# A change to a kernel

A Trainium2 kernel in Tile. Each change is traced through the code before it is run; then its result is given, and at the end why.

## The inputs

From the reference program:

~~~python
D_MODEL = 1024
BATCH = 1
SEQ = 512
DEPTH = 1
CHUNK = 64
N_MEM = 256
EPS = 1e-6
NEG_INF = -1e30
N_NORMS = 6
BRANCH_DIM = D_MODEL // 2
N_BRANCH = 3
HEAD_DIM = 64
A_Q_HEADS = BRANCH_DIM // HEAD_DIM
A_KV_HEADS = 2
A_GROUP = A_Q_HEADS // A_KV_HEADS
A_Q_DIM = A_Q_HEADS * HEAD_DIM
A_KV_DIM = A_KV_HEADS * HEAD_DIM
WINDOW = 128
WINDOW_CHUNKS = WINDOW // CHUNK
ATT_BLOCK = 128
SGU_CHUNK = 128
SGU_GROUPS = 4
SGU_DIM = BRANCH_DIM
SGU_GROUP_DIM = SGU_DIM // SGU_GROUPS
POOL_WINDOWS = (2, 4, 8, 16)
POOL_GROUPS = 4
POOL_DIM = BRANCH_DIM
POOL_GROUP_DIM = POOL_DIM // POOL_GROUPS
IN_SIZES = (A_Q_DIM, A_KV_DIM, A_KV_DIM, SGU_DIM, SGU_DIM, POOL_DIM, N_BRANCH * D_MODEL)
IN_DIM = A_Q_DIM + 2 * A_KV_DIM + 2 * SGU_DIM + POOL_DIM + N_BRANCH * D_MODEL
MEM_HEADS = 4
MEM_HEAD_DIM = 128
MEM_DIM = MEM_HEADS * MEM_HEAD_DIM
D_FF = 4 * D_MODEL
kernel_name = "hybrid_gated_parallel_streaming_trunk"
_drawn_inputs = setup_inputs
def setup_inputs(seed: int = 0) -> dict:
    key = jax.random.key(seed)
    ks = jax.random.split(key, 20)
    f32 = jnp.float32
    def dense(k, shape, fan_in):
        return jax.random.normal(k, shape, f32) * (fan_in ** -0.5)
    return {
        "x": jax.random.normal(ks[0], (BATCH, SEQ, D_MODEL), f32),
        "mem": jax.random.normal(ks[1], (BATCH, N_MEM, D_MODEL), f32),
        "g_norm": 1.0 + 0.1 * jax.random.normal(ks[2], (DEPTH, N_NORMS, D_MODEL), f32),
        "g_mem": 1.0 + 0.1 * jax.random.normal(ks[3], (DEPTH, D_MODEL), f32),
        "w_in": dense(ks[4], (DEPTH, D_MODEL, IN_DIM), D_MODEL),
        "attn_sinks": 0.5 * jax.random.normal(ks[5], (DEPTH, A_Q_HEADS), f32),
        "w_spatial": dense(ks[6], (DEPTH, SGU_GROUPS, SGU_CHUNK, SGU_CHUNK), SGU_CHUNK),
        "b_spatial": 1.0 + 0.1 * jax.random.normal(ks[7], (DEPTH, SGU_GROUPS, SGU_CHUNK), f32),
        "g_sgu": 1.0 + 0.1 * jax.random.normal(ks[8], (DEPTH, SGU_DIM), f32),
        "w_pool": dense(ks[9], (DEPTH, POOL_GROUPS, POOL_GROUP_DIM, POOL_GROUP_DIM), POOL_GROUP_DIM),
        "pool_scale": 1.0 + 0.1 * jax.random.normal(ks[10], (DEPTH, POOL_DIM), f32),
        "w_branch": dense(ks[11], (DEPTH, N_BRANCH, BRANCH_DIM, D_MODEL), BRANCH_DIM),
        "w_out": dense(ks[12], (DEPTH, D_MODEL, D_MODEL), D_MODEL),
        "w_q_mem": dense(ks[13], (DEPTH, D_MODEL, MEM_DIM), D_MODEL),
        "w_kv_mem": dense(ks[14], (DEPTH, D_MODEL, 2 * MEM_DIM), D_MODEL),
        "w_o_mem": dense(ks[15], (DEPTH, MEM_DIM, D_MODEL), MEM_DIM),
        "w_up": dense(ks[16], (DEPTH, D_MODEL, D_FF), D_MODEL),
        "w_down": dense(ks[17], (DEPTH, D_FF, D_MODEL), D_FF),
    }
def setup_inputs(seed=0):
    import zlib
    import numpy as np
    out = dict(_drawn_inputs(seed))
    spreads = {}
    factors = {'attn_sinks': 23.983}
    for name, (base, spread) in spreads.items():
        noise = np.random.default_rng([zlib.crc32(name.encode()), seed]).standard_normal(out[name].shape)
        drawn = base * np.exp(spread * noise) if base else spread * noise
        out[name] = __import__('jax').numpy.asarray(drawn.astype(out[name].dtype))
    for name, factor in factors.items():
        out[name] = (out[name] * factor).astype(out[name].dtype)
    return out
~~~

## The kernel

This version passes the check below.

~~~python
import math
from contextlib import ExitStack
import numpy as np
import concourse.bass as bass
import concourse.tile as tile
from concourse import mybir
from concourse._compat import with_exitstack
F32 = mybir.dt.float32
F32R = mybir.dt.float32r
AF = mybir.ActivationFunctionType
ALU = mybir.AluOpType
AX = mybir.AxisListType
P = 128
D = 1024
S = 512
NT = S // P
KD = D // P
HALF = 256
M = 256
EPS = 1e-6
NEG = -8e30
NSLOT, NHALF, NBIG = 29, 9, 8
NRING, NMORE = 6, 2
WARM = 8
LAG = 2
FILL0 = 2
AHEAD = 4
UPK, UP0 = 4, 6
NPAIR = 4
T_Q = 0
T_K = T_Q + 4
T_V = T_K + 1
T_SV = T_V + 1
T_SU = T_SV + 4
T_PC = T_SU + 4
T_GATE = T_PC + 4
T_BR = T_GATE + 24
T_OUT = T_BR + 12
T_QM = T_OUT + 8
T_KM = T_QM + 4
T_VM = T_KM + 4
T_OM = T_VM + 4
T_UP = T_OM + 4
T_DN = T_UP + 32
START = (T_K, T_V, T_Q)
N_W = T_DN + 32
C_ID, C_MA, C_M0, C_RC = 0, 128, 384, 640
C_N = 656
V_G, V_GM, V_PS = 0, 48, 56
V_N = 60
@with_exitstack
def trunk(ctx: ExitStack, tc: tile.TileContext, xT, memT, wst, cst, vec, rows, wsp, wpl, out):
    nc = tc.nc
    per = ctx.enter_context(tc.tile_pool(name="per", bufs=1))
    wp = ctx.enter_context(tc.tile_pool(name="wp", bufs=1))
    sl = ctx.enter_context(tc.tile_pool(name="sl", bufs=1))
    pp = ctx.enter_context(tc.tile_pool(name="pp", bufs=8, space=bass.MemoryType.PSUM))
    cs = per.tile([P, C_N], F32, name="cs")
    vc = per.tile([P, V_N], F32, name="vc")
    ident = cs[:, C_ID:C_ID + P]
    ones = per.tile([P, 1], F32, name="ones")
    mhalf = per.tile([P, 4], F32, name="mhalf")
    nc.vector.memset(ones, 1.0)
    nc.vector.memset(mhalf, -0.5)
    def slot(name, dt=F32, shape=None):
        return sl.tile(shape or [P, S], dt, name=name, tag="slot", bufs=NSLOT)
    late = []
    def half(name):
        return late[0].tile([P, HALF], F32, name=name, tag="half", bufs=NHALF)
    def tiny(name):
        return sl.tile([P, 4], F32, name=name, tag=name, bufs=3)
    def pair(name, shape=None):
        return slot(name + "h", F32R, shape), slot(name + "l", F32R, shape)
    def pair_of(pool, name):
        return tuple(pool.tile([P, S], F32R, name=name + z, tag="act", bufs=2 * KD) for z in "hl")
    def bank(name="ps"):
        return pp.tile([P, 512], F32, name=name, tag="ps")
    keep = tc.keep_in_program_order
    def mm(*args, **kw):
        keep(nc.tensor.matmul(*args, **kw))
    def turn(o, i):
        keep(nc.tensor.transpose(o, i, ident))
    wdma = {}
    nparts = [0]
    def parts_of(name, shape=None):
        nparts[0] += 1
        pool, n = (late[0], NMORE) if late and nparts[0] % 4 == 0 else (wp, NRING)
        return tuple(pool.tile(shape or [P, 1024], F32R, name=f"w{c}{name}", tag=f"w{c}", bufs=n) for c in ("hi", "lo"))
    def wraw(i):
        return wp.tile([P, 1024], F32, name=f"wraw{i}", tag="wraw", bufs=2)
    def wtiles(i):
        return wraw(i), *parts_of(i)
    def wtile(i, fence=()):
        raw, hi, lo = wtiles(i)
        wdma[i] = nc.sync.dma_start(raw, wst[i]).ins
        with ExitStack() as c:
            for ins in fence:
                c.enter_context(tc.issue_after(ins))
            split(hi, lo, raw)
        return hi, lo
    def after(i, dst, src):
        with tc.issue_after(wdma[i]):
            nc.sync.dma_start(dst, src)
    def free(ins):
        return ins
    def split(hi, lo, src, order=free):
        return (order(nc.scalar.copy(hi, src)).ins,
                order(nc.vector.tensor_tensor(lo, src, hi.bitcast(F32), op=ALU.subtract)).ins)
    def split_scaled(hi, lo, src, g, order=free):
        order(nc.scalar.activation(hi, src, AF.Identity, scale=g))
        order(nc.vector.scalar_tensor_tensor(lo, src, g, hi.bitcast(F32), op0=ALU.mult, op1=ALU.subtract))
    def mm3(o, a, b, first, last):
        mm(o, lhsT=a[0], rhs=b[0], start=first, stop=False)
        mm(o, lhsT=a[0], rhs=b[1], start=False, stop=False)
        mm(o, lhsT=a[1], rhs=b[0], start=False, stop=last)
    def blk(w, j, n=P):
        return tuple(z[:, j * n:(j + 1) * n] for z in w)
    def cut(act, lo, hi):
        return tuple(z[:, lo:hi] for z in act)
    def halfcut(hf):
        return hf * HALF, (hf + 1) * HALF
    def gemm(w, act, j0, nk, ps, lo=0, hi=S):
        for k in range(nk):
            mm3(ps, blk(w, j0 + k), cut(act[k], lo, hi), k == 0, k == nk - 1)
    def sqacc(sacc, src, first, n, eng=None, order=free):
        if first:
            order(nc.scalar.activation(sacc, src, AF.Square))
        else:
            sq = half("sq") if n == HALF else slot("sq")
            order(nc.scalar.activation(sq, src, AF.Square))
            order((eng or nc.vector).tensor_tensor(sacc, sacc, sq, op=ALU.add))
    class Rstd:
        def __init__(self, sacc, n, dim=D):
            self.t = n // P
            ps = bank()
            for i in range(self.t):
                mm(ps[:, i:i + 1], lhsT=sacc[:, i * P:(i + 1) * P], rhs=ones, start=True, stop=True)
            ms, self.rs = tiny("ms"), sl.tile([P, 4], F32, name="rs", tag="rs", bufs=4)
            nc.vector.tensor_scalar(ms[:, :self.t], ps[:, :self.t], 1.0 / dim, EPS, op0=ALU.mult, op1=ALU.add)
            nc.gpsimd.tensor_tensor(self.rs[:, :self.t], ms[:, :self.t], mhalf[:, :self.t], op=ALU.pow)
        def spread(self):
            ps = bank()
            for i in range(self.t):
                mm(ps[:, i * P:(i + 1) * P], lhsT=self.rs[:, i:i + 1].broadcast_to([P, P]), rhs=ident,
                   start=True, stop=True)
            return ps[:, :self.t * P]
        def copied(self):
            n = self.t * P
            t = half("rb") if n == HALF else slot("rb")
            self.end = nc.vector.tensor_copy(t, self.spread()).ins
            return t
    with ExitStack() as c1:
        a = c1.enter_context(tc.tile_pool(name="a", bufs=1))
        def whole(name, dt=F32, shape=None):
            return a.tile(shape or [P, 4, HALF], dt, name=name, tag="s", bufs=8)
        rows2 = [a.tile([P, 2, S], F32, name=f"xr{i}", tag="wq", bufs=4) for i in range(4)]
        prob = {0: whole("s0")}
        warm, ps = slot("warm"), bank()
        nc.vector.memset(warm, 0.0)
        nc.scalar.activation(warm[:, P:2 * P], warm[:, :P], AF.Identity)
        for _ in range(WARM):
            mm(ps[:, :P], lhsT=warm[:, :P], rhs=warm[:, :P], start=True, stop=True)
        x0 = [slot(f"x0_{k}") for k in range(KD)]
        xg = [pair(f"xg{k}") for k in range(KD)]
        sink = a.tile([P, 8], F32, name="sink", tag="sink")
        nc.sync.dma_start(vc, vec)
        raw = {i: wtiles(START[i]) for i in range(3)}
        order = [("x", 0), ("w", 0, 0), ("w", 1, 0), ("x", 1), ("x", 2), ("x", 3), ("w", 0, 1), ("w", 1, 1), ("x", 4),
                 ("x", 5), ("x", 6), ("x", 7)]
        for o in order:
            if o[0] == "x":
                nc.sync.dma_start(x0[o[1]], xT[o[1] * P:(o[1] + 1) * P, :])
            else:
                c = slice(o[2] * 512, (o[2] + 1) * 512)
                nc.sync.dma_start(raw[o[1]][0][:, c], wst[START[o[1]], :, c])
        nc.sync.dma_start(raw[2][0], wst[START[2]])
        nc.sync.dma_start(cs, cst)
        nc.sync.dma_start(sink, rows[0:1, 0:8].broadcast_to([P, 8]))
        for o in order:
            if o[0] == "x":
                split_scaled(*xg[o[1]], x0[o[1]], vc[:, V_G + o[1]:V_G + o[1] + 1], keep)
            else:
                c = slice(o[2] * 512, (o[2] + 1) * 512)
                r, h, l = raw[o[1]]
                split(h[:, c], l[:, c], r[:, c], keep)
        sacc = slot("sacc")
        for k in range(KD):
            if k == 3:
                split(*raw[2][1:], raw[2][0], keep)
            sqacc(sacc, x0[k], k == 0, S, order=keep)
        def block(i, w=None, fence=()):
            ps = bank()
            gemm(w or wtile(i, fence), xg, 0, KD, ps)
            return ps
        def scaled(ps, name):
            t = slot(name)
            nc.vector.tensor_tensor(t, ps, rb0, op=ALU.mult)
            return t
        pk, pv = bank(), bank()
        for k in range(KD):
            for ps, w in ((pk, raw[0][1:]), (pv, raw[1][1:])):
                mm3(ps, blk(w, k), xg[k], k == 0, k == KD - 1)
        pq = [block(T_Q, raw[2][1:])]
        r0 = Rstd(sacc, S)
        pq.append(block(T_Q + 1))
        rb0 = r0.copied()
        vs = scaled(pv, "vs")
        def slot1(name, dt=F32, shape=None):
            return a.tile(shape or [P, S], dt, name=name, tag="slot1", bufs=4)
        kk = slot1("kh", F32R), slot1("kl", F32R)
        split(*kk, scaled(pk, "ks"))
        vh, vl = (slot1(z, F32R, [P, NT, P]) for z in ("vh", "vl"))
        q = []
        for b in range(4):
            if b > 1:
                pq.append(block(T_Q + b))
            q.append(pair(f"q{b}"))
            qend = split(*q[b], scaled(pq[b], f"qs{b}"))
        def quad(name, dt=F32R):
            return a.tile([P, 4, S], dt, name=name, tag="y", bufs=4)
        yah, yal = quad("yah"), quad("yal")
        nsink = a.tile([P, 8], F32, name="nsink", tag="nsink")
        with tc.issue_after(r0.end):
            nc.vector.tensor_scalar_mul(nsink, sink, -1.0)
        units = [(n, h) for n in range(NT) for h in range(2)]
        ptr, exps, ends, stats, maxed = {}, [], {}, {}, {}
        raws = {}
        def products(n):
            ks = max(n - 1, 0) * P
            ps = {(h, bp): bank() for bp in range(2) for h in range(2)}
            for b in range(4):
                for x, y, z in ((0, 0, 0), (0, 1, 1), (1, 0, 2)):
                    for h in range(2):
                        r = slice(h * 64, (h + 1) * 64)
                        mm(ps[h, b // 2][:, b % 2 * 256:(b % 2 + 1) * 256], lhsT=q[b][x][r, n * P:(n + 1) * P],
                           rhs=kk[y][r, ks:ks + 256], start=z == 0, stop=z == 2)
            for h in range(2):
                raws[2 * n + h] = [ps[h, bp] for bp in range(2)]
        def scores(i):
            n, h = units[i]
            mo = C_MA if n else C_M0
            mask = cs[:, mo:mo + 256].unsqueeze(1).broadcast_to([P, 2, 256])
            if i:
                prob[i] = whole(f"s{i}")
            mx, ng, es, den, rd = (tiny(z) for z in ("mx", "ng", "es", "den", "rd"))
            for bp in range(2):
                nc.vector.tensor_tensor(prob[i][:, 2 * bp:2 * bp + 2, :], raws[i][bp].rearrange("p (j k) -> p j k", j=2),
                                        mask, op=ALU.add)
            nc.vector.tensor_reduce(mx, prob[i], op=ALU.max, axis=AX.X)
            sk = sink[:, 4 * h:4 * h + 4]
            nc.vector.scalar_tensor_tensor(ng, mx, -0.125, nsink[:, 4 * h:4 * h + 4], op0=ALU.mult, op1=ALU.min)
            maxed[i] = nc.vector.tensor_tensor(es, sk, ng, op=ALU.add).ins
            for b in range(4):
                z = prob[i][:, b, :]
                nc.scalar.activation(z, z, AF.Exp, bias=ng[:, b:b + 1], scale=0.125, accum_out=den[:, b:b + 1])
            exps.append(nc.scalar.activation(es, es, AF.Exp).ins)
            stats[i] = es, den, rd
        def normalised(i):
            es, den, rd = stats[i]
            nc.vector.tensor_tensor(den, den, es, op=ALU.add)
            nc.vector.reciprocal(rd, den)
            for b in range(4):
                z = prob[i][:, b, :]
                nc.scalar.activation(z, z, AF.Identity, scale=rd[:, b:b + 1])
        def turned(i):
            n, h = units[i]
            ptr[i] = tuple(whole(f"t{i}{z}", F32R, [P, 2, S]) for z in "hl")
            for kb in range(2 if n else 1):
                pt = bank()
                for b in range(4):
                    turn(pt[:, b * P:(b + 1) * P], prob[i][:, b, kb * P:(kb + 1) * P])
                ends[i] = split(*(z[:, kb, :] for z in ptr[i]), pt)
        def mixed(i):
            n, h = units[i]
            r = slice(h * 64, (h + 1) * 64)
            ks = max(n - 1, 0)
            po = bank()
            nb = 2 if n else 1
            for kb in range(nb):
                mm3(po, (vh[:, ks + kb, :], vl[:, ks + kb, :]), tuple(z[:, kb, :] for z in ptr[i]), kb == 0, kb == nb - 1)
            po4 = po[r].rearrange("p (b i) -> p b i", b=4)
            split(yah[r, :, n * P:(n + 1) * P], yal[r, :, n * P:(n + 1) * P], po4)
        def fence(j):
            i = j - FILL0 - AHEAD
            if i >= 0:
                return exps[min(i, len(exps) - 1)], maxed[min(i, len(exps) - 1)]
            return qend if j > 1 else (r0.end,)
        ssv = a.tile([P, NT], F32, name="ssv", tag="ssv")
        vn, wsv = [], []
        def vgate(t):
            if not wsv:
                wsv.extend(wtile(T_SV + i, fence(8 + i)) for i in range(4))
            ps = bank()
            for k in range(KD):
                mm3(ps, cut(xg[k], t * P, (t + 1) * P), blk(wsv[k // 2], k % 2, 512), k == 0, k == KD - 1)
            vn.append(ps)
        def vgelu(t):
            gv = slot1(f"gv{t}")
            nc.scalar.activation(gv, vn[t], AF.Gelu_apprx_tanh, scale=r0.rs[:, t:t + 1])
            nc.scalar.activation(slot("sq"), gv, AF.Square, accum_out=ssv[:, t:t + 1])
            vn[t] = gv
        c, u = quad("c", F32), quad("u", F32)
        def into(z, g, i, j):
            nc.vector.tensor_tensor(z[:, g, :], block(i, None, fence(j)), rb0, op=ALU.mult)
        def window(g):
            w = 2 << g
            cg = cur = c[:, g, :]
            step = 1
            while step < w:
                nx = slot(f"c{g}_{step}")
                nc.vector.tensor_tensor(nx[:, step:], cur[:, step:], cur[:, :S - step], op=ALU.add)
                nc.scalar.copy(nx[:, :step], cur[:, :step])
                cur = nx
                step *= 2
            nc.vector.tensor_tensor(cur[:, :w], cur[:, :w], cs[:, C_RC:C_RC + w], op=ALU.mult)
            nc.vector.tensor_tensor(cg[:, :w], cur[:, :w], cg[:, :w], op=ALU.subtract)
            nc.vector.scalar_tensor_tensor(cg[:, w:], cur[:, w:], 1.0 / w, cg[:, w:], op0=ALU.mult, op1=ALU.subtract)
        fill = [lambda g=g: into(c, g, T_PC + g, g) for g in range(4)] + [
            lambda g=g: into(u, g, T_SU + g, 4 + g) for g in range(4)] + [lambda t=t: vgate(t) for t in range(NT)]
        for i in range(len(units) + LAG):
            if i == 0:
                for _ in range(FILL0):
                    fill.pop(0)()
            if i < len(units):
                if i % 2 == 0:
                    products(i // 2)
                scores(i)
            if 1 <= i <= len(units):
                normalised(i - 1)
            if i >= LAG:
                turned(i - LAG)
            fill.pop(0)()
            if i == 0:
                pt = bank()
                for n in range(NT):
                    turn(pt[:, n * P:(n + 1) * P], vs[:, n * P:(n + 1) * P])
                split(vh, vl, pt.rearrange("p (n c) -> p n c", n=NT))
            if i >= LAG:
                mixed(i - LAG)
            if 3 <= i < 7:
                window(i - 3)
            if i == 5:
                for j in range(4):
                    after(T_SU + 3, rows2[j], xT[2 * j * P:2 * (j + 1) * P, :].rearrange("(j p) s -> p j s", p=P))
        with tc.issue_after(exps[-1]):
            for t in range(NT):
                vgelu(t)
            for g in range(4):
                nc.scalar.activation(u[:, g, :], u[:, g, :], AF.Gelu_apprx_tanh)
        bsp, gsg = slot("bsp", F32, [P, 4, P]), slot("gsg")
        wsT, wpool = slot("wsT", F32, [P, 4, P]), slot("wpool", F32, [P, 4, P])
        after(T_SV, gsg, rows[0:1, 520:1032].broadcast_to([P, 512]))
        after(T_SV, wsT, wsp)
        after(T_SV, bsp.rearrange("p g i -> p (g i)"), rows[0:1, 8:520].broadcast_to([P, 512]))
        after(T_SV, wpool, wpl)
        nc.gpsimd.memset(wsT[64:128, :, 0:64], 0.0)
        msv, rsv = tiny("msv"), tiny("rsv")
        nc.vector.tensor_scalar(msv, ssv, 1.0 / 512, EPS, op0=ALU.mult, op1=ALU.add)
        nc.gpsimd.tensor_tensor(rsv, msv, mhalf, op=ALU.pow)
        def sub(o, p, q):
            nc.vector.tensor_tensor(o, p, q, op=ALU.subtract)
        def add(o, p, q):
            nc.vector.tensor_tensor(o, p, q, op=ALU.add)
        def mul(o, p, q):
            nc.vector.tensor_tensor(o, p, q, op=ALU.mult)
        def each(y):
            return [tuple(z[:, b, :] for z in y) for b in range(4)]
        ys = {0: each((yah, yal))}
        ncr = a.tile([P, NT], F32, name="nrs", tag="nrs")
        nc.vector.tensor_scalar_mul(ncr, r0.rs, -1.0)
        xs = {i: tuple(whole(f"x{i}{z}", F32R) for z in "hl") for i in (5, 7, 6, 3)}
        def quarters(j):
            lo, hi = rows2[j], rows2[2 + j]
            with tc.issue_after(exps[-1]):
                for i in range(2):
                    for r, k in ((lo, 2 * j + i), (hi, 4 + 2 * j + i)):
                        nc.scalar.activation(r[:, i, :], r[:, i, :], AF.Identity, scale=vc[:, V_G + k:V_G + k + 1])
            a0, a1, b0, b1 = lo[:, :, :HALF], lo[:, :, HALF:], hi[:, :, :HALF], hi[:, :, HALF:]
            def cast(i, src, sign=None):
                h, l = (z[:, 2 * j:2 * j + 2, :] for z in xs[i])
                if sign:
                    split_scaled(h, l, src, sign)
                else:
                    split(h, l, src)
            sub(b1, b1, a1)
            cast(5, b1)
            sub(a1, a0, a1)
            cast(7, a1)
            add(a0, a0, b1)
            cast(6, a0, -1.0)
            sub(b0, a0, b0)
            cast(3, b0)
        def block_of(i, j, tb):
            t = slice(tb * P, (tb + 1) * P)
            if i in xs:
                return tuple(z[:, j, t] for z in xs[i])
            hf, k = {1: (0, j), 2: (0, 4 + j), 4: (1, 4 + j)}[i]
            return tuple(z[:, hf * HALF + tb * P:hf * HALF + (tb + 1) * P] for z in xg[k])
        wq, sg, acc, pss = {}, {}, {}, {}
        def quarter(n, ab, of="wq"):
            got = []
            for pp in range(2):
                t = (a.tile([P, 1024], F32, name=f"wq{ab}", tag="wq", bufs=4) if of == "wq" else wraw(f"q{ab}"))
                nc.sync.dma_start(t, wst[T_GATE + 8 * n + 2 * ab + pp])
                got.append(t)
            return got
        def gathered(n):
            wq[0], wq[1] = quarter(n, 0), quarter(n, 1)
        def plus(q, n, ab):
            for pp in range(2):
                nc.gpsimd.dma_start(q[pp], wst[T_GATE + 8 * n + 2 * ab + pp], accum_op=ALU.add)
        def gready(n, i):
            if i == 1:
                src = wq[0]
            if i == 5:
                for pp in range(2):
                    add(wq[0][pp], wq[0][pp], wq[1][pp])
                src = wq[0]
            if i == 2:
                src = wq[2] = quarter(n, 2, "raw")
            if i == 6:
                src = wq[0]
            if i == 7:
                src = wq[1]
            if i == 4:
                for pp in range(2):
                    add(wq[0][pp], wq[0][pp], wq[2][pp])
                src = wq[0]
            if i == 3:
                src = quarter(n, 3, "raw")
            ws = []
            for pp in range(2):
                w = parts_of(f"g{i}")
                split(*w, src[pp])
                ws.append(w)
            if i == 5:
                plus(wq[0], n, 3)
                plus(wq[1], n, 3)
            if i == 4 and n < 2:
                gathered(n + 1)
            return ws
        GROUP = {1: "y", 6: "y", 7: "y", 4: "y", 5: "z", 3: "z", 2: "x"}
        AT = {1: (0, 0), 2: (0, 0), 6: (0, 1), 3: (0, 1), 7: (1, 1), 4: (1, 0)}
        def gproduct(n, i, ws):
            for tb in range(2):
                g = GROUP[i]
                if i in (1, 5, 2):
                    pss[g, tb] = bank()
                ps = pss[g, tb]
                for j in range(4):
                    x1, w1 = block_of(i, j, tb), cut(ws[j // 2], j % 2 * 512, j % 2 * 512 + 512)
                    for z, (p1, q1) in enumerate(((0, 0), (0, 1), (1, 0))):
                        mm(ps, lhsT=x1[p1], rhs=w1[q1], start=i in (1, 5, 2) and j == 0 and z == 0,
                           stop=j == 3 and z == 2, skip_group_check=i not in (1, 5, 2))
                if i == 5:
                    continue
                hf, cc = AT[i]
                t = 2 * hf + tb
                if i in (1, 6, 7, 4):
                    sg[t, cc] = (slot1 if cc == hf else slot)(f"g{t}{cc}")
                z = sg[t, cc]
                if i in (1, 6, 7):
                    nc.scalar.copy(z, ps)
                if i == 2:
                    add(z, z, ps)
                if i == 7:
                    add(z, z, pss["z", tb])
                if i == 3:
                    add(z, z, ps)
                if i in (2, 3, 4, 7):
                    nc.scalar.activation(z, ps if i == 4 else z, AF.Sigmoid, scale=(ncr if cc else r0.rs)[:, t:t + 1])
                    if n == 0:
                        mul(acc[t, cc], acc[t, cc], z)
        def bunit(n, cc, t, ws):
            ps = bank()
            for b in range(4):
                mm3(ps, cut(ys[n][b], t * P, (t + 1) * P), cut(ws[b // 2], b % 2 * 512, b % 2 * 512 + 512), b == 0, b == 3)
            if n == 0:
                acc[t, cc] = slot(f"acc{t}{cc}")
                nc.scalar.copy(acc[t, cc], ps)
            else:
                z = sg[t, cc]
                mul(z, z, ps)
                add(acc[t, cc], acc[t, cc], z)
        def bready(n, cc):
            return [wtile(T_BR + 4 * n + 2 * cc + p) for p in range(2)]
        def spatial():
            yb = quad("ybh"), quad("ybl")
            ys[1] = each(yb)
            for g in range(4):
                ps = bank()
                for n in range(NT):
                    mm(ps[:, n * P:(n + 1) * P], lhsT=vn[n][:, g * P:(g + 1) * P], rhs=wsT[:, g, :], start=True, stop=True)
                t = slot(f"sp{g}")
                nc.vector.tensor_tensor(t.rearrange("p (n i) -> p n i", n=NT), ps.rearrange("p (n i) -> p n i", n=NT),
                                        bsp[:, g:g + 1, :].broadcast_to([P, NT, P]), op=ALU.add)
                mul(t, t, u[:, g, :])
                split(*ys[1][g], t)
        def pooled():
            ps = [bank() for _ in range(4)]
            for g in range(4):
                mm(ps[g], lhsT=wpool[:, g, :], rhs=c[:, g, :], start=True, stop=True)
            yc = quad("ych"), quad("ycl")
            ys[2] = each(yc)
            for g in range(4):
                split_scaled(*ys[2][g], ps[g], vc[:, V_PS + g:V_PS + g + 1])
        mg = []
        def merged(hf):
            if not mg:
                mg.extend(pair(f"mg{k}") for k in range(KD))
            for k in range(0, KD, 2):
                pt = bank()
                for kk2 in range(2):
                    for tb in range(2):
                        turn(pt[:, kk2 * HALF + tb * P:kk2 * HALF + (tb + 1) * P],
                             acc[2 * hf + tb, k // 4][:, (k % 4 + kk2) * P:(k % 4 + kk2 + 1) * P])
                for kk2 in range(2):
                    split(*cut(mg[k + kk2], *halfcut(hf)), pt[:, kk2 * HALF:(kk2 + 1) * HALF])
        G = [1, 5, 2, 6, 7, 4, 3]
        steps = [("B", 0, 0), ("B", 0, 1), ("S",), ("P",)] + [("G", 0, i) for i in G] + [("G", 1, i) for i in G] + [
            ("B", 1, 0), ("B", 1, 1)] + [("G", 2, i) for i in G] + [("E", 0), ("E", 1)]
        got = {}
        def prepare(st):
            if st == ("B", 0, 1):
                quarters(0)
                for t in range(NT):
                    nc.vector.scalar_tensor_tensor(vn[t], vn[t], rsv[:, t:t + 1], gsg, op0=ALU.mult, op1=ALU.mult)
            if st == ("S",):
                quarters(1)
                gathered(0)
            if st[0] == "B":
                return bready(*st[1:])
            if st[0] == "G":
                return gready(*st[1:])
            if st[0] == "E":
                return bready(2, st[1])
        for n in range(-2, len(steps)):
            if n + 2 < len(steps):
                got[n + 2] = prepare(steps[n + 2])
            if n < 0:
                continue
            st = steps[n]
            if st[0] == "B":
                for t in range(NT):
                    bunit(*st[1:], t, got[n])
            if st[0] == "S":
                spatial()
            if st[0] == "P":
                pooled()
            if st[0] == "G":
                gproduct(*st[1:], got[n])
        e = got[len(steps) - 2], got[len(steps) - 1]
        for t in range(NT):
            for cc in range(2):
                bunit(2, cc, t, e[cc])
                if (t, cc) == (2, 0):
                    merged(0)
    late.append(ctx.enter_context(tc.tile_pool(name="late", bufs=1)))
    x = [slot(f"x{k}") for k in range(KD)]
    for k in range(KD):
        after(T_BR + 9, x[k], xT[k * P:(k + 1) * P, :])
    def gvec(i, k):
        return vc[:, V_G + i * KD + k:V_G + i * KD + k + 1]
    class Boundary:
        def __init__(self, big, w0, act, nk, gi, xg):
            self.big, self.w0, self.act, self.nk, self.gi, self.xg = big, w0, act, nk, gi, xg
            self.ws, self.yg, self.sa, self.sb, self.r, self.rb, self.rx = ({} for _ in range(7))
        def block(self, hf, d0, d1):
            nk, per = self.nk, KD // self.nk
            for d in range(d0, d1):
                if hf == 0 and d % per == 0:
                    self.ws[d // per] = wtile(self.w0 + d // per)
                if d == 0:
                    self.sa[hf] = half("sa")
                if d % 4 == 0:
                    self.yg[hf, d // 4] = self.big(f"yg{hf}{d}")
            pss = {d: bank() for d in range(d0, d1)}
            for ks in ((0, nk - 1), (nk - 1, nk)):
                for d in range(d0, d1):
                    for k in range(*ks):
                        mm3(pss[d][:, :HALF], blk(self.ws[d // per], (d % per) * nk + k),
                            cut(self.act[k], *halfcut(hf)), k == 0, k == nk - 1)
            for d in range(d0, d1):
                ps = pss[d][:, :HALF]
                sqacc(self.sa[hf], ps, d == 0, HALF)
                nc.scalar.activation(self.yg[hf, d // 4][:, d % 4, :], ps, AF.Identity, scale=gvec(self.gi, d))
        def gemm(self, hf, d0=0, d1=KD):
            for d in range(d0, d1, 2):
                self.block(hf, d, d + 2)
        def sums(self, hf):
            self.r[hf] = Rstd(self.sa[hf], HALF)
        def norm(self, hf, d0=0, d1=KD):
            lo, hi = halfcut(hf)
            if d0 == 0:
                self.rb[hf] = self.r[hf].spread()
                self.sb[hf] = half("sb")
            rb = self.rb[hf]
            for d in range(d0, d1):
                yg, xs = self.yg[hf, d // 4][:, d % 4, :], x[d][:, lo:hi]
                nc.vector.tensor_tensor(yg, yg, rb, op=ALU.mult)
                nc.vector.tensor_tensor(xs, xs, yg, op=ALU.add)
                split_scaled(*cut(self.xg[d], lo, hi), xs, gvec(self.gi + 1, d))
                sqacc(self.sb[hf], xs, d == 0, HALF, nc.gpsimd)
        def xsums(self, hf):
            self.rx[hf] = Rstd(self.sb[hf], HALF)
    with ExitStack() as c2:
        m = c2.enter_context(tc.tile_pool(name="m", bufs=1))
        def big(name, dt=F32):
            return m.tile([P, 4, HALF], dt, name=name, tag="big", bufs=NBIG)
        ssm = half("ssm")
        mh = [(big(f"mh{i}", F32R), big(f"ml{i}", F32R)) for i in range(2)]
        mx = [tuple(z[:, k % 4, :] for z in mh[k // 4]) for k in range(KD)]
        mt = [half(f"mt{k}") for k in range(KD)]
        for k, t in enumerate(mt):
            nc.scalar.dma_start(t, memT[k * P:(k + 1) * P, :])
        for k, t in enumerate(mt):
            split_scaled(*mx[k], t, vc[:, V_GM + k:V_GM + k + 1])
            sqacc(ssm, t, k == 0, M, nc.gpsimd)
        xm = [pair_of(m, f"xm{k}") for k in range(KD)]
        first = Boundary(big, T_OUT, mg, KD, 1, xm)
        first.gemm(0, 0, 2)
        merged(1)
        first.gemm(0, 2)
        first.gemm(1, 0, 2)
        first.sums(0)
        first.gemm(1, 2, 4)
        first.norm(0, 0, 4)
        rm = Rstd(ssm, M)
        first.gemm(1, 4, 6)
        first.norm(0, 4, 8)
        first.gemm(1, 6, 8)
        rbm = rm.copied()
        qm = [pair(f"qm{h}") for h in range(4)]
        wqm, rbx = [wtile(T_QM + h) for h in range(4)], {}
        def qsplit(hf, h, ps):
            t = half("qt")
            nc.vector.tensor_tensor(t, ps[:, :HALF], rbx[hf], op=ALU.mult)
            split(*cut(qm[h], *halfcut(hf)), t)
        pss = [bank() for _ in range(4)]
        for k in range(KD):
            for h in range(4):
                mm3(pss[h][:, :HALF], blk(wqm[h], k), cut(xm[k], 0, HALF), k == 0, k == KD - 1)
            if k == 1:
                first.sums(1)
            if k == 2:
                first.xsums(0)
            if k == 4:
                first.norm(1)
        rbx[0] = first.rx[0].copied()
        for h in range(4):
            qsplit(0, h, pss[h])
        km = [pair(f"km{h}", [P, 2, M]) for h in range(2)]
        def keys(h):
            ps = bank()
            gemm(wtile(T_KM + h), mx, 0, KD, ps[:, :M], 0, M)
            t = half("kt")
            nc.vector.tensor_tensor(t, ps[:, :M], rbm, op=ALU.mult)
            split(*(z[:, h % 2, :] for z in km[h // 2]), t)
        def queries(h):
            ps = bank()
            gemm(wqm[h], xm, 0, KD, ps[:, :HALF], HALF, S)
            if h == 0:
                rbx[1] = first.rx[1].copied()
            qsplit(1, h, ps)
        vm, wvm = [pair(f"vm{t}") for t in range(2)], []
        pvm = {}
        def values(t, k0, k1):
            if not wvm:
                wvm.extend(wtile(T_VM + i) for i in range(4))
            if k0 == 0:
                pvm[t] = bank()
            for k in range(k0, k1):
                mm3(pvm[t], cut(mx[k], t * P, (t + 1) * P), blk(wvm[k // 2], k % 2, 512), k == 0, k == KD - 1)
            if k1 == KD:
                split_scaled(*vm[t], pvm[t], rm.rs[:, t:t + 1])
        sc = 1.0 / math.sqrt(128.0)
        om = [pair(f"om{h}") for h in range(4)]
        sx, ptm, omend = {}, {}, {}
        def mscores(t):
            sx[t] = [bank() for _ in range(2)]
            for h in range(4):
                mm3(sx[t][h // 2][:, h % 2 * 256:(h % 2 + 1) * 256], cut(qm[h], t * P, (t + 1) * P),
                    tuple(z[:, h % 2, :] for z in km[h // 2]), True, True)
        def softmax(t):
            ng, den, rd = tiny("ng"), tiny("den"), tiny("rd")
            for hp in range(2):
                ps = sx[t][hp].rearrange("p (j k) -> p j k", j=2)
                hs = slice(2 * hp, 2 * hp + 2)
                s = sx[t][hp] = slot(f"sx{t}{hp}", F32, [P, 2, 256])
                nc.vector.tensor_reduce(ng[:, hs], ps, op=ALU.max, axis=AX.X)
                nc.vector.tensor_scalar_mul(ng[:, hs], ng[:, hs], -sc)
                for j in range(2):
                    h = 2 * hp + j
                    nc.scalar.activation(s[:, j, :], ps[:, j, :], AF.Exp, bias=ng[:, h:h + 1], scale=sc,
                                         accum_out=den[:, h:h + 1])
                nc.vector.reciprocal(rd[:, hs], den[:, hs])
                nc.vector.tensor_tensor(s, s, rd[:, hs].unsqueeze(2).broadcast_to([P, 2, 256]), op=ALU.mult)
        def mturned(t):
            hf, tt = divmod(t, 2)
            if tt == 0:
                ptm[hf] = [(big(f"pmh{hf}{kb}", F32R), big(f"pml{hf}{kb}", F32R)) for kb in range(2)]
            for kb in range(2):
                pt = bank()
                for h in range(4):
                    turn(pt[:, h * P:(h + 1) * P], sx[t][h // 2][:, h % 2, kb * P:(kb + 1) * P])
                split(*(z[:, :, tt * P:(tt + 1) * P] for z in ptm[hf][kb]), pt.rearrange("p (h i) -> p h i", h=4))
        def mmixed(hf):
            for h in range(4):
                po = bank()
                for kb in range(2):
                    mm3(po[:, :HALF], cut(vm[kb], h * P, (h + 1) * P), tuple(z[:, h, :] for z in ptm[hf][kb]),
                        kb == 0, kb == 1)
                omend[hf] = split(*cut(om[h], *halfcut(hf)), po[:, :HALF])
        xf = [pair(f"xf{k}") for k in range(KD)]
        second = Boundary(big, T_OM, om, 4, 3, xf)
        for h in range(4):
            keys(h)
            if h == 2:
                first.xsums(1)
        queries(0)
        queries(1)
        mscores(0)
        softmax(0)
        queries(2)
        queries(3)
        mscores(1)
        softmax(1)
        values(0, 0, 8)
        mturned(0)
        values(1, 0, 4)
        mturned(1)
        values(1, 4, 8)
        mscores(2)
        mmixed(0)
        softmax(2)
        mscores(3)
        softmax(3)
        second.gemm(0, 0, 4)
        mturned(2)
        second.gemm(0, 4, 6)
        mturned(3)
        second.gemm(0, 6, 8)
        mmixed(1)
        second.sums(0)
        second.gemm(1, 0, 2)
        second.norm(0, 0, 1)
        for d in range(2, KD, 2):
            second.gemm(1, d, d + 2)
            second.norm(0, d - 1, d + 1)
        second.norm(0, 7, 8)
    with ExitStack() as c3:
        f = c3.enter_context(tc.tile_pool(name="f", bufs=1))
        dr = c3.enter_context(tc.tile_pool(name="dr", bufs=1, space=bass.MemoryType.DRAM))
        rel = {}
        def relu2(ps, i, lo, hi):
            g, a, j = i // 8, i % 8 // 4, i % 4
            if (g, a) not in rel:
                rel[g, a] = f.tile([P, NPAIR, S], F32, name=f"r{g}{a}", tag="r", bufs=2)
            z = rel[g, a][:, j, lo:hi]
            nc.scalar.activation(z, ps[:, :hi - lo], AF.Relu)
            nc.scalar.activation(z, z, AF.Square)
        def whole(name):
            return f.tile([P, 1024], F32, name=name, tag="q", bufs=8)
        qs = {}
        def loads(g, *quarters):
            for ab in quarters:
                for pp in range(2):
                    i = T_DN + 8 * g + 4 * ab[0] + 2 * ab[1] + pp
                    qs[g, ab, pp] = whole(f"q{ab[0]}{ab[1]}")
                    wdma[i] = nc.sync.dma_start(qs[g, ab, pp], wst[i]).ins
                    if ab == (0, 1):
                        nc.gpsimd.dma_start(qs[g, ab, pp], wst[i + 4], accum_op=ALU.add)
        wup = [wtile(T_UP + i, omend[0 if i < 2 else 1]) for i in range(UP0)]
        pss = [bank() for _ in range(UPK)]
        for k in range(KD):
            for j in range(UPK):
                mm3(pss[j][:, :HALF], blk(wup[j], k), cut(xf[k], 0, HALF), k == 0, k == KD - 1)
            if k == 2:
                second.sums(1)
            if k == 3:
                second.xsums(0)
            if k == 4:
                second.norm(1)
        for i in range(UPK):
            relu2(pss[i], i, 0, HALF)
        for j in range(UPK, UP0):
            ps = bank()
            gemm(wup[j], xf, 0, KD, ps[:, :HALF], 0, HALF)
            relu2(ps, j, 0, HALF)
        loads(0, (0, 0), (0, 1))
        for j in range(UP0):
            ps = bank()
            gemm(wup[j], xf, 0, KD, ps[:, :HALF], HALF, S)
            if j == 0:
                second.xsums(1)
            relu2(ps, j, HALF, S)
        rq = [per.tile([P, 4], F32, name=f"rq{hf}") for hf in range(2)]
        rq32 = [per.tile([P, 4], F32, name=f"rqs{hf}") for hf in range(2)]
        for hf in range(2):
            r = second.rx[hf].rs[:, :2]
            nc.vector.tensor_tensor(rq[hf][:, :2], r, r, op=ALU.mult)
            nc.vector.tensor_scalar_mul(rq32[hf][:, :2], rq[hf][:, :2], 1.0 / 32)
        xd = dr.tile([S, D], F32, name="xd")
        def xturned(t):
            xs = whole(f"xs{t}")
            for c in range(2):
                pt = bank()
                for j in range(4):
                    turn(pt[:, j * P:(j + 1) * P], x[4 * c + j][:, t * P:(t + 1) * P])
                nc.scalar.copy(xs[:, c * 512:(c + 1) * 512], pt)
            nc.sync.dma_start(xd[t * P:(t + 1) * P, :], xs)
        def up(i, w):
            ps = bank()
            gemm(w, xf, 0, KD, ps)
            relu2(ps, i, 0, S)
        acc, sums = {}, {}
        def sub(o, p, q):
            nc.vector.tensor_tensor(o, p, q, op=ALU.subtract)
        def add(o, p, q):
            nc.vector.tensor_tensor(o, p, q, op=ALU.add)
        def halves(g, a):
            return rel[g, a][:, :, :HALF], rel[g, a][:, :, HALF:]
        def parts(src, name):
            act = parts_of(f"a{name}", [P, NPAIR, HALF])
            split(*act, src)
            return act
        def ready(g, i):
            def q(ab, pp):
                return qs[g, ab, pp]
            def new(name):
                sums[g, name] = f.tile([P, NPAIR, HALF], F32, name=name, tag="s", bufs=2)
                return sums[g, name]
            def plus(ab, of):
                for pp in range(2):
                    nc.gpsimd.dma_start(q(ab, pp), wst[T_DN + 8 * g + 4 * of[0] + 2 * of[1] + pp],
                                        accum_op=ALU.add)
            a0, a1 = halves(g, 0)
            if i == 1:
                first, second = a0, (0, 0)
            if i == 7:
                first, second = new("s3"), (0, 1)
                sub(first, a0, a1)
            if i > 1 and i != 7:
                b0, b1 = halves(g, 1)
            if i == 5:
                first, second = new("s1"), (0, 0)
                sub(first, b1, a1)
            if i == 6:
                first, second = new("s2"), (0, 0)
                add(first, sums[g, "s1"], a0)
            if i == 4:
                first, second = b1, (0, 0)
            if i == 3:
                first, second = sums[g, "s2"], (1, 1)
                sub(first, first, b0)
            if i == 2:
                first, second = b0, (1, 0)
            act, ws = parts(first, i), []
            for pp in range(2):
                w = parts_of(f"b{i}")
                split(*w, q(second, pp))
                ws.append(w)
            if i in (1, 5, 6):
                plus((0, 0), {1: (0, 1), 5: (1, 1), 6: (1, 0)}[i])
            return act, ws
        def product(g, i, act, ws):
            for tb in range(2):
                ps = bank()
                for j in range(NPAIR):
                    mm3(ps, tuple(z[:, j, tb * P:(tb + 1) * P] for z in act), cut(ws[j // 2], j % 2 * 512, j % 2 * 512 + 512),
                        j == 0, j == NPAIR - 1)
                if g == 0:
                    acc[i, tb] = (slot(f"m{i}{tb}") if i not in (1, 7) else
                                  f.tile([P, S], F32, name=f"m{i}{tb}", tag="m", bufs=4))
                    nc.scalar.copy(acc[i, tb], ps)
                else:
                    add(acc[i, tb], acc[i, tb], ps)
        RESULT = {(0, 0): 2, (0, 1): 3, (1, 0): 4, (1, 1): 7}
        def combine():
            for tb in range(2):
                p = {n: acc[n, tb] for n in range(1, 8)}
                add(p[2], p[2], p[1])
                sub(p[6], p[6], p[1])
                sub(p[7], p[6], p[7])
                sub(p[4], p[4], p[7])
                sub(p[7], p[7], p[5])
                sub(p[5], p[6], p[5])
                sub(p[3], p[5], p[3])
        xt, gy = {}, []
        def down(a, act, ws):
            for t in range(NT):
                hf, tb = divmod(t, 2)
                got, ms = [], None
                for lo, hi in ((0, 512), (512, 768), (768, 1024)) if a and t == NT - 1 else ((0, 512), (512, 1024)):
                    n, c = hi - lo, lo // 512
                    ps = bank()[:, :n]
                    for j in range(4):
                        x2 = cut(act[j], t * P, (t + 1) * P) if a else tuple(z[:, j, tb * P:(tb + 1) * P] for z in act[hf])
                        mm3(ps, x2, cut(ws[j], lo, hi), j == 0, j == 3)
                    yv = acc[RESULT[hf, c], tb][:, lo - 512 * c:hi - 512 * c]
                    add(yv, yv, ps)
                    if a:
                        s2, m2 = tiny("s2")[:, 0:1], tiny("m2")[:, 0:1]
                        nc.scalar.activation(slot("sq")[:, :n], yv, AF.Square, scale=rq32[hf][:, tb:tb + 1], accum_out=s2)
                        yg = slot("yg")[:, :n]
                        nc.vector.tensor_tensor(yg, yv, gy[c][:, lo - 512 * c:hi - 512 * c], op=ALU.mult)
                        if ms is None:
                            nc.vector.tensor_scalar_add(m2, s2, EPS)
                        else:
                            add(m2, s2, ms)
                        got.append((lo, hi, yv, yg))
                        ms = m2
                if a:
                    rs, rr = tiny("rst")[:, 0:1], tiny("rr")[:, 0:1]
                    nc.gpsimd.tensor_tensor(rs, ms, mhalf[:, 0:1], op=ALU.pow)
                    nc.vector.tensor_tensor(rr, rs, rq[hf][:, tb:tb + 1], op=ALU.mult)
                    for lo, hi, yv, yg in got:
                        nc.vector.scalar_tensor_tensor(yv, yg, rr, xt[t][:, lo:hi], op0=ALU.mult, op1=ALU.add)
                        if hi % 512 == 0:
                            nc.sync.dma_start(out[t * P:(t + 1) * P, hi - 512:hi], acc[RESULT[hf, hi // 512 - 1], tb])
        steps = [("X", 0), ("X", 1), ("U", 6), ("M", 0, 1), ("X", 2), ("U", 7), ("X", 3), ("M", 0, 7)]
        for g in range(3):
            u = 8 * g + 8
            if g:
                steps += [("U", u - 4), ("U", u - 3), ("M", g, 1), ("U", u - 2), ("U", u - 1), ("M", g, 7)]
            steps += [("U", u), ("M", g, 5), ("U", u + 1), ("M", g, 6), ("U", u + 2), ("M", g, 4), ("U", u + 3),
                      ("M", g, 3), ("M", g, 2)]
        steps += [("C",)] + [("U", i) for i in range(28, 32)] + [("D", 0), ("D", 1)]
        def prepare(st):
            if st[0] == "U":
                return wtile(T_UP + st[1])
            if st[0] == "D":
                a = st[1]
                if a == 0:
                    gy.extend(slot(f"gy{c}") for c in range(2))
                    for c in range(2):
                        nc.sync.dma_start(gy[c], rows[0:1, 1032 + c * 512:1032 + (c + 1) * 512].broadcast_to([P, 512]))
                if a == 0:
                    act = [tuple(f.tile([P, NPAIR, HALF], F32R, name=f"e{c}", tag="q", bufs=8) for c in "hl")
                           for _ in range(2)]
                    for z, src in zip(act, halves(3, a)):
                        split(*z, src)
                else:
                    act = [pair(f"e{j}") for j in range(4)]
                    for j in range(4):
                        split(*act[j], rel[3, a][:, j, :])
                ws = [wtile(T_DN + 24 + 4 * a + j) for j in range(4)]
                if a == 0:
                    for t in range(NT):
                        xt[t] = whole(f"xt{t}")
                        nc.sync.dma_start(xt[t], xd[t * P:(t + 1) * P, :])
                return act, ws
            if st[0] == "M":
                g, i = st[1:]
                if st[1:] == (0, 1):
                    loads(0, (1, 1), (1, 0))
                got = ready(g, i)
                if i == 4 and g < 2:
                    loads(g + 1, (0, 0), (0, 1))
                if i == 2 and g < 2:
                    loads(g + 1, (1, 1), (1, 0))
                return got
        got = {}
        for n in range(-2, len(steps)):
            if n >= 0 and steps[n] == ("D", 0):
                got[n + 1] = prepare(steps[n + 1])
            if n + 2 < len(steps) and n + 2 != len(steps) - 1:
                got[n + 2] = prepare(steps[n + 2])
            if n < 0:
                continue
            st = steps[n]
            if st[0] == "X":
                xturned(st[1])
            elif st[0] == "U":
                up(st[1], got.pop(n))
            elif st[0] == "M":
                product(st[1], st[2], *got.pop(n))
            elif st[0] == "C":
                combine()
            else:
                down(st[1], *got.pop(n))
def _stationary(w, cols):
    k = w.shape[0] // P
    return [np.ascontiguousarray(w[:, c].reshape(k, P, P).transpose(1, 0, 2)).reshape(P, k * P) for c in cols]
def _stream(w_in, w_branch, w_out, w_q_mem, w_kv_mem, w_o_mem, w_up, w_down):
    r = np.arange
    blocks = lambda o, n: [r(o + i * P, o + (i + 1) * P) for i in range(n)]
    heads = [np.concatenate([r(b * 64, b * 64 + 64), r((4 + b) * 64, (4 + b) * 64 + 64)]) for b in range(4)]
    moving = lambda w: [np.ascontiguousarray(w[2 * i * P:2 * (i + 1) * P].reshape(2, P, 512).transpose(1, 0, 2))
                        .reshape(P, 1024) for i in range(4)]
    pairs = lambda t: [np.concatenate(t[i:i + 2], axis=1) for i in range(0, len(t), 2)]
    two = lambda w, k, c: np.concatenate([w[(k + j) * P:(k + j + 1) * P, c * 512:(c + 1) * 512] for j in range(2)], axis=1)
    t = _stationary(w_in, heads + blocks(512, 2))
    t += moving(w_in[:, 1280:1792])
    t += _stationary(w_in, blocks(768, 4))
    t += _stationary(w_in, blocks(1792, 4))
    for n in range(3):
        w = w_in[:, 2304 + n * D:2304 + (n + 1) * D]
        t += [two(w, 4 * a + 2 * p, c) for a in range(2) for c in range(2) for p in range(2)]
    for n in range(3):
        wb = w_branch[n]
        if n == 0:
            wb = wb[np.concatenate(heads)]
        t += [two(wb, 2 * p, c) for c in range(2) for p in range(2)]
    t += _stationary(w_out, blocks(0, 8))
    t += _stationary(w_q_mem, blocks(0, 4))
    t += _stationary(w_kv_mem, blocks(0, 4))
    t += moving(w_kv_mem[:, 512:])
    t += pairs(_stationary(w_o_mem, blocks(0, 8)))
    t += _stationary(w_up, blocks(0, 32))
    t += [two(w_down, 8 * g + 4 * a + 2 * p, c) for g in range(3) for a in range(2) for c in range(2) for p in range(2)]
    t += [w_down[i * P:(i + 1) * P] for i in range(24, 32)]
    return np.stack(t)
def _constants():
    c = np.zeros((P, C_N), np.float32)
    c[:, C_ID:C_ID + P] = np.eye(P)
    q = np.arange(P)[:, None] // 64
    k = np.arange(256)[None, :] // 64
    c[:, C_MA:C_MA + 256] = np.where((k <= q + 2) & (k >= q), 0.0, NEG)
    c[:, C_M0:C_M0 + 256] = np.where(k <= q, 0.0, NEG)
    c[:, C_RC:C_RC + 16] = 1.0 / (np.arange(16) + 1.0)
    return c
def kernel(**inputs):
    import concourse.bacc as bacc
    from concourse.bass_utils import run_bass_kernel_spmd
    v = {k: np.asarray(a) for k, a in inputs.items()}
    cols = lambda a: a.reshape(-1, P).T
    w = {k: v[k][0] for k in ("w_in", "w_branch", "w_out", "w_q_mem", "w_kv_mem", "w_o_mem", "w_up", "w_down")}
    arrays = {
        "xT": np.ascontiguousarray(v["x"][0].T),
        "memT": np.ascontiguousarray(v["mem"][0].T),
        "wst": _stream(**w),
        "cst": _constants(),
        "vec": np.ascontiguousarray(np.concatenate(
            [cols(v["g_norm"][0]), cols(v["g_mem"][0]), cols(v["pool_scale"][0])], axis=1)),
        "rows": np.concatenate([v["attn_sinks"][0], v["b_spatial"][0].reshape(-1), v["g_sgu"][0],
                                v["g_norm"][0, 5]])[None, :],
        "wsp": np.ascontiguousarray(v["w_spatial"][0].transpose(2, 0, 1)),
        "wpl": np.ascontiguousarray(v["w_pool"][0].transpose(1, 0, 2)),
    }
    nc = bacc.Bacc("TRN2", target_bir_lowering=False, num_devices=1)
    args = [nc.dram_tensor(k, a.shape, mybir.dt.from_np(a.dtype), kind="ExternalInput").ap()
            for k, a in arrays.items()]
    args.append(nc.dram_tensor("out", (S, D), F32, kind="ExternalOutput").ap())
    with tile.TileContext(nc) as tc:
        trunk(tc, *args)
    r = run_bass_kernel_spmd(nc, [arrays], core_ids=[0])
    return r.results[0]["out"][None]
~~~

## The check

Each version is built for the chip and then run in the instruction-level simulator with its race detector on. The run must end, and the outputs must be finite and agree with the reference within bounds. A version can fail by a data race, a semaphore race, a deadlock, NaN or inf, wrong values, a read of memory that it has not written, or a refusal by the build. The simulator fills memory that was never written with NaN and refuses most reads of bytes that still belong to an earlier tile. Tile gives a tile its slot at its first write; tiles of one tag take their slots in the order in which the code first writes them, while other ready work may be reordered; a deadlock over slots is found when the kernel is built.

## Change 1, to the kernel above

~~~diff
--- before.py
+++ after.py
@@ -610,17 +610,25 @@
         ssm = half("ssm")
         mh = [(big(f"mh{i}", F32R), big(f"ml{i}", F32R)) for i in range(2)]
         mx = [tuple(z[:, k % 4, :] for z in mh[k // 4]) for k in range(KD)]
-        mt = [half(f"mt{k}") for k in range(KD)]
-        for k, t in enumerate(mt):
-            nc.scalar.dma_start(t, memT[k * P:(k + 1) * P, :])
-        for k, t in enumerate(mt):
-            split_scaled(*mx[k], t, vc[:, V_GM + k:V_GM + k + 1])
-            sqacc(ssm, t, k == 0, M, nc.gpsimd)
+        mt = {}
+        def fetched(k):
+            mt[k] = half(f"mt{k}")
+            nc.gpsimd.dma_start(mt[k], memT[k * P:(k + 1) * P, :])
+        def memory(k):
+            if k + 4 < KD:
+                fetched(k + 4)
+            split_scaled(*mx[k], mt[k], vc[:, V_GM + k:V_GM + k + 1])
+            sqacc(ssm, mt[k], k == 0, M, nc.gpsimd)
+        for k in range(4):
+            fetched(k)
         xm = [pair_of(m, f"xm{k}") for k in range(KD)]
         first = Boundary(big, T_OUT, mg, KD, 1, xm)
-        first.gemm(0, 0, 2)
-        merged(1)
-        first.gemm(0, 2)
+        for d in range(0, KD, 2):
+            first.gemm(0, d, d + 2)
+            if d == 0:
+                merged(1)
+            memory(d)
+            memory(d + 1)
         first.gemm(1, 0, 2)
         first.sums(0)
         first.gemm(1, 2, 4)
~~~

### Trace

1. The diff has one file and one hunk, in four pieces.
   - `mt` changes from a list of eight `half` tiles to a dict filled by `fetched(k)`. The load of `memT[k*P:(k+1)*P, :]`, shape [128, 256] F32, moves from `nc.scalar.dma_start` to `nc.gpsimd.dma_start`.
   - `memory(k)` fetches `k + 4`, then does `split_scaled` into `mx[k]` (tag "big") and `sqacc` into `ssm` (tag "half").
   - `for k in range(4): fetched(k)` primes four tiles.
   - `first.gemm(0, 0, 2)`, `merged(1)`, `first.gemm(0, 2)` become a loop with two `memory` calls after each block of two.
   - No PSUM bank, hand-written semaphore or shape is altered.

2. Coverage of the loop. The trips are d = 0, 2, 4, 6.
   - `memory(0)` fetches 4 and uses 0; `memory(1)` fetches 5 and uses 1.
   - In the trip d = 4, `memory(4)` tests 8 < 8, fetches nothing and uses 4.
   - The last trip uses 6 and 7.
   - Tiles 0–3 come from the priming loop and 4–7 from `memory(0..3)`. Each `mt[k]` is therefore written by its DMA, whole, before the code reads it, and under its own key. No KeyError and no read of unwritten bytes follows.

3. Is the projection's arithmetic kept?
   - `gemm(hf, d0, d1)` steps `for d in range(d0, d1, 2)` and calls `block(hf, d, d + 2)`. The old calls gave blocks 0, then `merged(1)`, then 2, 4, 6. The new loop gives 0, `merged(1)`, 2, 4, 6.
   - The matmul order, which `keep` fixes, is identical, since `memory` issues no matmul.
   - `parts_of` is called by the same callers in the same sequence, so the `nparts[0] % 4` choice between `wp` and `late[0]` is unmoved.
   - The global `d` in the loop is not captured by any pending lambda; the Boundary methods use their own `d`.

4. Tag "half", nine slots. Could the new first-write order starve it?
   - Priming takes mt0–mt3: 4 slots.
   - Block d = 0 first writes sa0 (5), then the `sq` for d = 1 (6). `nc.vector` adds that sq into sa0, after which it is free.
   - `memory(0)` writes mt4 (7 at most, 6 once sq is gone) and ssm (8 at most). mt0 then loses its last reader, the Square activation.
   - `memory(1)` writes mt5 (9 at most if nothing had been released), and its own `sq` then needs a slot from the earlier sq or from mt0. Both end by instructions earlier in the code that need nothing later.

5. Middle and last trips of the same tag.
   - Entering block d = 2: mt2–mt5, sa0, ssm make 6 long-lived tiles, leaving three slots for squares.
   - In `memory(2)` with mt6 added: mt2–mt6, sa0, ssm are 7, leaving two for squares. `memory(3)` with mt7 is the same.
   - Later trips only shrink: entering d = 6, mt6, mt7, sa0, ssm are 4.
   - After `memory(7)` only sa0 and ssm remain, joined by sa1, sb0 and transients. The long-lived tiles stay below nine at every point, and each wait looks back to a finished consumer.

6. Is there a cycle through the Pool queue? DMA issues for mt4–mt7 now share it with `ssm += sq` adds and the `pow` operations.
   - The mt4 fetch stands before the first memory add and, by step 4, needs no slot that such an add must release.
   - The mt6 fetch in `memory(2)` may wait for a square's slot: that square belongs to sqacc on VectorE, or to the Pool add of `memory(1)`, which precedes it in code. mt0 and mt1 are likewise released by ScalarE and VectorE reads of earlier code.
   - No wait points to a Pool instruction written later. The cycle does not form.

7. Does the PE order make one? `first.sums(0)` needs sa0, finished by block d = 6. `rm = Rstd(ssm, M)` needs the add of `memory(7)`. Neither chain contains a matmul written after those calls. The squares in the blocks use the half slots counted above, so PSUM banks still drain, two per block.

8. Tag "big", eight slots.
   - The old first writes were mh0, ml0, mh1, ml1, yg00, yg04, yg10, yg14.
   - The new ones are yg00 in block 0, mh0 and ml0 in `memory(0)`, yg04 in block d = 4, mh1 and ml1 in `memory(4)`, then yg10 in `gemm(1, 0, 2)` and yg14 in `gemm(1, 4, 6)`.
   - That is still exactly eight before any reuse. The next user is `ptm[0]` in `mturned(0)`, four tiles. By then both `norm(0, ...)` and `norm(1)` have been written, so all four yg tiles can be released. mh and ml are held until `keys` and `values`.
   - `values(1, 4, 8)` still comes after `mturned(0)` and `mturned(1)`, which need only the four yg slots. `ptm[1]` and the second Boundary's yg come after `values` ends. No new shortage.

9. Is the new DMA legal and ordered?
   - Source and destination are both F32, so there is no cast, accumulate or transpose. The Trainium skill's DMA page lists plain DMAs from GpSimd as SWDGE, and the kernel already uses that queue for `accum_op`.
   - Issue order there gives no completion order; that page says data is safe only after the full completion semaphore. Tile derives that wait for each reader of `mt[k]`.
   - The reverse direction, a DMA into a slot whose old readers are on ScalarE, VectorE or Pool, gets its wait from the tile release.

10. Reuse of pool "a" memory: `late` opens after "a" closes, so a half tile may cover the old wq bytes, last touched by the Pool accumulate DMAs `plus(...)` of gate n = 2. Those results are read by `gready` i = 6 and i = 7 splits, written before; the release of those tiles waits for all accessors, including DMAs. The queue change removes no hand-written wait, as `nc.scalar.dma_start` carried none.

11. Readers of `mx` and `ssm`: `keys(h)` and `values` read all eight `mx` after the loop, and `rm` reads `ssm` after `gemm(1, 4, 6)` is prepared. All of `memory(0..7)` precedes them in code. `ssm` is first written in full by the Square at k == 0, so no NaN enters the add.

12. SWDGE descriptor generation can stall behind 2-port DVE operations, as the skill's SBUF page says; that is time only. The loads are 128 rows of 1 KiB each, far from any descriptor limit.

13. Weighing: no fault was met. The riskiest new access is the fetch of mt5 and the following square in `memory(1)`, where nine half slots may all be taken. It closes because `order((eng or nc.vector).tensor_tensor(sacc, sacc, sq, op=ALU.add))` of the earlier block frees one with no later dependence. The forecast is that the version passes with the same values.

Verdict before the run: it passes the check (chance of passing: 92 in 100).

### Result

The version passed the check. It also gave the right result on a Trainium2 chip.

## Why change 1 passed

A near version deadlocked:

~~~text
DeadlockException: Deadlock detected!
Tile sq_2920 (needed by I-2921, InstActivation from kernel.py::130) is waiting for a slot of tag 'half' of pool 'late' (bufs=9); all of that tag's slots are held by mt0_2822, mt1_2823, mt2_2824, mt3_2825, mt4_2826, mt5_2827, mt6_2828, mt7_2829, sa_2860.
Tile wraw64_3539 (needed by I-3542, InstDMACopy from kernel.py::95) is waiting for a slot of tag 'wraw' of pool 'wp' (bufs=2); all of that tag's slots are held by wraw62_3527, wraw63_3533.
[cut]
~~~

From that version to this one:

~~~diff
--- before.py
+++ after.py
@@ -611,10 +611,15 @@
         mh = [(big(f"mh{i}", F32R), big(f"ml{i}", F32R)) for i in range(2)]
         mx = [tuple(z[:, k % 4, :] for z in mh[k // 4]) for k in range(KD)]
-        mt = [half(f"mt{k}") for k in range(KD)]
-        for k, t in enumerate(mt):
-            nc.gpsimd.dma_start(t, memT[k * P:(k + 1) * P, :])
+        mt = {}
+        def fetched(k):
+            mt[k] = half(f"mt{k}")
+            nc.gpsimd.dma_start(mt[k], memT[k * P:(k + 1) * P, :])
         def memory(k):
+            if k + 4 < KD:
+                fetched(k + 4)
             split_scaled(*mx[k], mt[k], vc[:, V_GM + k:V_GM + k + 1])
             sqacc(ssm, mt[k], k == 0, M, nc.gpsimd)
+        for k in range(4):
+            fetched(k)
         xm = [pair_of(m, f"xm{k}") for k in range(KD)]
         first = Boundary(big, T_OUT, mg, KD, 1, xm)
~~~

The place where the near version breaks is the `half` tag (`NHALF` = 9) in block d = 0. There `sqacc` for d = 1 first-writes an `sq` before any `memory(k)` has read an `mt`.

In the version that passes, `for k in range(4): fetched(k)` holds mt0–mt3; `sa` is the fifth tile and `sq` the sixth. The VectorE add into `sa` frees `sq`. `fetched(k + 4)` then adds one tile per `memory(k)` while `memory(k)` retires one. At worst, mt0–mt5, `sa`, an unreleased `sq` and `ssm` fill nine slots, and `sq` and mt0 are freed by instructions already written.

The near version fetched all eight in `mt = [half(f"mt{k}") for k in range(KD)]`. Its message lists mt0–mt7 and `sa` as holders, with `sq_2920` waiting. mt0 is released only after its Square into `ssm`, and `ssm` is first written after that `sq` under the same tag, so neither can proceed. The `wraw64` wait is likely a consequence.

The rule comes from the message and from Tile's order of first writes within a tag. In the kernel before the change all eight were also fetched, but their readers stood before `first.gemm(0, 0, 2)`, so only `ssm` (the ninth tile) preceded the first reuse.

The trace in hindsight. Step 4 decided it: six `half` tiles at the first block's square, and at most nine in `memory(1)`, each wait looking back.

Step 10 is false in "last touched by the Pool accumulate DMAs": in gate n = 2, `gready` i = 4 comes later, adds `wq[2]` into `wq[0]` and splits it, so i = 4 also reads those bytes.

Step 11 is false in "`rm` reads `ssm` after `gemm(1, 4, 6)`": `rm = Rstd(ssm, M)` stands just before that call. All eight `memory` calls still precede it.

The build settles the doubts about cycles over `half`, `big` and the Pool queue. The pass in the simulator and the right result on the chip cover the moved loads.

To carry over. When a loop's consumers move behind other code that first-writes tiles of the same tag, count the slots held at that first write. If they fill the tag, check that at least one holder can be released without a tile of that tag written later.
